# A change to a kernel

A Trainium2 kernel in Tile. Each change is traced through the code before it is run; then its result is given, and at the end why.

## The inputs

From the reference program:

~~~python
D_MODEL = 2048
BATCH = 1
SEQ = 512
DEPTH = 1
HEAD_DIM = 64
A_HEADS = 8
A_WIDTH = A_HEADS * HEAD_DIM
DILATED_PAIRS = ((128, 1), (512, 4), (2048, 16))
B_WIDTH = 512
CONV_WIDTH = 31
C_Q_HEADS = 16
C_KV_HEADS = 2
C_WIDTH = C_Q_HEADS * HEAD_DIM
C_WINDOW = 128
MIX_WIDTH = A_WIDTH + B_WIDTH + C_WIDTH
IN_WIDTHS = (A_WIDTH, A_WIDTH, A_WIDTH,
             B_WIDTH, B_WIDTH,
             C_WIDTH, C_KV_HEADS * HEAD_DIM, C_KV_HEADS * HEAD_DIM)
IN_WIDTH = sum(IN_WIDTHS)
D_FF = -(-(8 * D_MODEL) // (3 * 256)) * 256
BLOCK = 128
EPS = 1e-6
kernel_name = "hybrid_dilated_conformer_swa_sink_block"
_drawn_inputs = setup_inputs
def setup_inputs(seed: int = 0) -> dict:
    key = jax.random.key(seed)
    ks = jax.random.split(key, 17)
    f32 = jnp.float32
    nrm = lambda k, shp: jax.random.normal(k, shp, dtype=f32)
    return {
        "x": nrm(ks[0], (BATCH, SEQ, D_MODEL)),
        "norm1_g": 1.0 + 0.02 * nrm(ks[1], (DEPTH, D_MODEL)),
        "w_in": nrm(ks[2], (DEPTH, D_MODEL, IN_WIDTH)) * D_MODEL ** -0.5,
        "a_q_g": 1.0 + 0.02 * nrm(ks[3], (DEPTH, HEAD_DIM)),
        "a_k_g": 1.0 + 0.02 * nrm(ks[4], (DEPTH, HEAD_DIM)),
        "conv_w": nrm(ks[5], (DEPTH, CONV_WIDTH, B_WIDTH)) * CONV_WIDTH ** -0.5,
        "conv_b": 0.02 * nrm(ks[6], (DEPTH, B_WIDTH)),
        "conv_ln_g": 1.0 + 0.02 * nrm(ks[7], (DEPTH, B_WIDTH)),
        "conv_ln_b": 0.02 * nrm(ks[8], (DEPTH, B_WIDTH)),
        "c_q_g": 1.0 + 0.02 * nrm(ks[9], (DEPTH, HEAD_DIM)),
        "c_k_g": 1.0 + 0.02 * nrm(ks[10], (DEPTH, HEAD_DIM)),
        "c_sinks": 0.5 * nrm(ks[11], (DEPTH, C_Q_HEADS)),
        "w_out": nrm(ks[12], (DEPTH, MIX_WIDTH, D_MODEL)) * MIX_WIDTH ** -0.5,
        "norm2_g": 1.0 + 0.02 * nrm(ks[13], (DEPTH, D_MODEL)),
        "w_gate": nrm(ks[14], (DEPTH, D_MODEL, D_FF)) * D_MODEL ** -0.5,
        "w_up": nrm(ks[15], (DEPTH, D_MODEL, D_FF)) * D_MODEL ** -0.5,
        "w_down": nrm(ks[16], (DEPTH, D_FF, D_MODEL)) * D_FF ** -0.5,
    }
def setup_inputs(seed=0):
    import zlib
    import numpy as np
    out = dict(_drawn_inputs(seed))
    spreads = {}
    factors = {'norm1_g': 6.191,
     'a_q_g': 8.0,
     'a_k_g': 8.0,
     'conv_b': 17.287,
     'conv_ln_g': 35.366,
     'conv_ln_b': 36.42,
     'c_q_g': 8.0,
     'c_k_g': 8.0,
     'c_sinks': 200.0,
     'norm2_g': 12.438}
    for name, (base, spread) in spreads.items():
        noise = np.random.default_rng([zlib.crc32(name.encode()), seed]).standard_normal(out[name].shape)
        drawn = base * np.exp(spread * noise) if base else spread * noise
        out[name] = __import__('jax').numpy.asarray(drawn.astype(out[name].dtype))
    for name, factor in factors.items():
        out[name] = (out[name] * factor).astype(out[name].dtype)
    return out
~~~

## The kernel

This version passes the check below. Parts that the changes do not touch are left out, as marked.

~~~python
from collections import defaultdict
from contextlib import ExitStack
import concourse.bass as bass
import concourse.tile as tile
from concourse import mybir
from concourse._compat import with_exitstack
from concourse.masks import make_identity
F32 = mybir.dt.float32
F32R = mybir.dt.float32r
I32 = mybir.dt.int32
AF = mybir.ActivationFunctionType
ALU = mybir.AluOpType
P = 128
T = 512
NT = T // P
D = 2048
KT = D // P
HD = 64
HALF = (slice(0, HD), slice(HD, 2 * HD))
EPS = 1e-6
BIG = -1.0e30
NF = 44
F_CHUNKS = [44]
N_IN = 30
HEAD4 = 4
TAPS = 31
NB = 4
OUT_ORDER = (list(range(16)), [n + o for n in range(6) for o in (0, 8)] + [6, 7, 14, 15])
TAP_TICKS = 1.72
SQ, VD, TD, EV = 3, 4, 2, 1
C_TICKS = (1, 6, 2, 2, 2, 2, 5, 1, 3)
A_TICKS = (0, 8, 2, 1, 3, 1, 3, 1, 2)
PROJ = ("bu0 bg0 bu1 bg1 cv ck cq0 bu2 cq3 cq1 cq5 bu3 cq2 bg2 cq7 "
        "bg3 ak2 cq4 ak0 av0 cq6 aq0 ak1 av1 aq1 av2 aq2 ak3 av3 aq3").split()
ROWS = "c0 c1 c2 c4 c5 c3 c7 c6 a0 a1 b2 b1 b0 b3 a2 a3".split()
N_SLOTS = 75
RAW_PLAIN = "22b sb 21 22a 11 sa 12".split()
RAW_BUFS = 7
RAW_EARLY = 5
SPLIT_BUFS = 3
X_AHEAD = 8
SPLIT_AHEAD = 2
ORDER = (5, 1, 7, 6, 2, 4, 3)
TH = T // 2
NJ = KT // 2
NP = NF // 2
GU_ORDER = [*range(1, 5), *range(6, NP), 0, 5]
STAY = (0, 5)
_A = [0, 0, 0, 0, 1, 2, 3, 4]
_B = [n + 5 for n in range(8)]
_C = [n + 13 for n in range(8)]
DOWN = [(n, *w) for ab in (zip(_A, _B), zip(_B, _C)) for n, w in enumerate(ab)]
DOWN += [(0, 13, 18), *((n, 13 + n, NP + _A[n]) for n in (3, 2, 1, 4, 5, 6, 7)), (0, 18, NP)]
FROM = [min(w[1] for w in DOWN[t:]) for t in range(len(DOWN))]
UP_TO = [max(end, 21 if n == 0 and 13 <= first else 0) for n, first, end in DOWN]
UP_TO = [max(UP_TO[:t + 1]) for t in range(len(DOWN))]
LAST = {n: t for t, (n, _, _) in enumerate(DOWN)}
FIRST = {n: t for t, (n, _, _) in reversed([*enumerate(DOWN)])}
LAID = (5, 7, 6, 4, 3, 1, 2)
C_G1, C_G2, C_CW, C_CB, C_LG, C_LB, C_QK, C_SINK, C_ALL = 0, 16, 32, 156, 160, 164, 168, 172, 188
class Ticks:
    def __init__(self):
        self.now = 0
        self.due = defaultdict(list)
    def after(self, n, fn, *args):
        self.due[self.now + n].append((fn, args))
    def tick(self):
        for fn, args in self.due.pop(self.now, []):
            fn(*args)
        self.now += 1
    def drain(self):
        while self.due:
            self.tick()
class Heads(dict):
    def __init__(self, shared):
        super().__init__()
        self.shared = shared
    def __missing__(self, key):
        return self.shared[key]
@with_exitstack
def kernel_body(ctx: ExitStack, tc: tile.TileContext, xT, wi, wo, wgu, wd, cst_in, outT):
    nc = tc.nc
    cp = ctx.enter_context(tc.tile_pool(name="consts", bufs=1))
    wp = ctx.enter_context(tc.tile_pool(name="weights", bufs=1))
    sp = ctx.enter_context(tc.tile_pool(name="slots", bufs=N_SLOTS))
    ctx.enter_context(tc.manual_schedule())
    psum = {}
    def open_banks(**pools):
        if psum:
            psum.pop("stack").close()
        psum["stack"] = ctx.enter_context(ExitStack())
        for name, bufs in pools.items():
            psum[name] = psum["stack"].enter_context(
                tc.tile_pool(name=f"{name}{len(pools)}", bufs=bufs, space=bass.MemoryType.PSUM))
    open_banks(banks=8)
    ticks = Ticks()
    def slot(name, dt=F32, cols=T):
        return sp.tile([P, cols], dt, name=name, tag="s")
    def bank(name, cols=T):
        return psum["banks"].tile([P, cols], F32, name=name, tag="b")
    units = [wi[0][:, :T], wi[0][:, T:]] + [wi[u] for u in range(1, 2 * N_IN)]
    units += [wo[2 * n + half] for half in range(2) for n in OUT_ORDER[half]]
    entries, works = [], []
    sums = defaultdict(list)
    first_sum = []
    raws, held = {}, {}
    def take(buf, key, n=1024):
        assert buf not in held
        held[buf] = key
        raws[key] = (wp.tile([P, 1024], F32, name=f"w{key}", tag=f"raw{buf}", bufs=1), n)
        return raws[key][0]
    def drop(key):
        for buf in [b for b, k in held.items() if k == key]:
            held.pop(buf)
        return raws.pop(key)
    for u, unit in enumerate(units):
        entries.append((RAW_PLAIN[u % RAW_BUFS], u, [unit]))
        works.append((u, True, nc.vector))
    def group(name, m, n, blocks):
        key = {k: (k, name) for k in ("11", "12", "21", "22", "s")}
        for k in ("21", "22", "11", "12"):
            entries.append((k + "ab"[m] if k == "22" else k, key[k], blocks[k]))
        u = len(works)
        def add(to, a, b, last=None):
            def go():
                if to == a:
                    out = raws[key[to]][0]
                else:
                    out = take("s" + "ab"[m], key[to], n)
                nc.gpsimd.tensor_add(out[:, :n], raws[key[a]][0][:, :n], raws[key[b]][0][:, :n])
                if last:
                    drop(key[last])
            return go
        sums[u - 4].append(add("s", "21", "22"))
        sums[u - 3].append(add("21", "21", "11"))
# ... lines 136 to 139 left out
    for p in GU_ORDER:
        for m in range(2):
            group(f"{'gu'[m]}{p}", m, 1024, {f"{i + 1}{k + 1}": [wgu[4 * (p + i * NP) + 2 * m + k]]
                                             for i in range(2) for k in range(2)})
    def down_block(n, half, first, end):
        parts = [(first, min(end, NP)), (0, end - NP)] if first < NP else [(first - NP, end - NP)]
        return [bass.AP(tensor=wd.tensor, offset=wd.offset + (n * P * NF + half * NP + a) * P,
                        ap=[[NF * P, P], [1, (b - a) * P]]) for a, b in parts if b > a]
    for t, (n, first, end) in enumerate(DOWN):
        group(f"d{t}", t % 2, (end - first) * P, {f"{i + 1}{k + 1}": down_block(n + 8 * i, k, first, end)
                                                  for i in range(2) for k in range(2)})
    splits, nears = {}, {}
    at = {"entry": 0, "split": 0, "use": 0}
    def pump(limit):
        while at["entry"] < len(entries) and len(raws) < limit and entries[at["entry"]][0] not in held:
            buf, key, parts = entries[at["entry"]]
            t, o = take(buf, key, sum(p.shape[-1] for p in parts)), 0
            for part in parts:
                nc.sync.dma_start(t[:, o:o + part.shape[-1]], part)
                o += part.shape[-1]
            at["entry"] += 1
    def near_of(u, t, n):
        if u not in nears:
            nears[u] = psum["high"].tile([P, 1024], F32R, name=f"wn{u}", tag="h")
            nc.scalar.copy(nears[u][:, :n], t[:, :n])
    def split_up_to(i):
        while at["split"] <= min(i, len(works) - 1):
# ... lines 167 to 169 left out
            hi = wp.tile([P, 1024], F32R, name=f"wh{u}", tag="hi", bufs=SPLIT_BUFS)
            lo = wp.tile([P, 1024], F32R, name=f"wl{u}", tag="lo", bufs=SPLIT_BUFS)
            if eng or "high" not in psum:
                eng = eng or nc.vector
                nc.scalar.copy(hi[:, :n], t[:, :n])
                eng.tensor_sub(lo[:, :n], t[:, :n], hi[:, :n].bitcast(F32))
            else:
                near_of(u, t, n)
                near = nears.pop(u)
                nc.scalar.copy(hi[:, :n], t[:, :n])
                nc.vector.tensor_sub(lo[:, :n], t[:, :n], near[:, :n].bitcast(F32))
            splits[u] = (hi, lo)
            at["split"] += 1
    def sums_now():
        for fn in sums.pop(at["use"], ()):
            fn()
    def next_unit(ahead=SPLIT_AHEAD):
        sums_now()
        u = at["use"]
        at["use"] += 1
        split_up_to(u + ahead)
        pump(RAW_EARLY if u < 20 else RAW_BUFS)
        return splits.pop(u)
    def mm3(out, wh, wl, xh, xl, start, stop):
        nc.tensor.matmul(out, wh, xh, start=start, stop=False)
        nc.tensor.matmul(out, wh, xl, start=False, stop=False)
        nc.tensor.matmul(out, wl, xh, start=False, stop=stop)
    cst = cp.tile([P, C_ALL], F32, name="cst")
    nc.scalar.dma_start(cst, cst_in)
    xs = []
    def load_first(k):
        x = slot(f"x{k}")
        nc.sync.dma_start(x, xT[k])
        xs.append(x)
# ... lines 204 to 208 left out
    nhalf = cp.tile([P, 8], F32, name="nhalf")
    nc.vector.memset(nhalf, -0.5)
    early = cp.tile([P, 1], F32, name="early")
    nc.scalar.activation(early, nhalf[:, :1], AF.Square)
    ident = cp.tile([P, P], F32, name="ident")
    make_identity(nc, ident)
    ones = cp.tile([P, 1], F32, name="ones")
    nc.vector.memset(ones, 1.0)
    bones = cp.tile([P, 2], F32, name="bones")
# ... lines 218 to 220 left out
    def col(i):
        return cst[:, i:i + 1]
    def stat_rows(out, src, rhs):
        for i in range(NT):
            nc.tensor.matmul(out[:, i], src[:, i * P:(i + 1) * P], rhs, start=True, stop=True)
    def spread(src4, name, b=None):
        b = bank(name) if b is None else b
        for i in range(NT):
            nc.tensor.transpose(b[:, i * P:(i + 1) * P], src4[:, i:i + 1].to_broadcast([P, P]), ident)
        return b
    def small(name, cols=NT):
        return cp.tile([P, cols], F32, name=name, tag="small", bufs=24)
# ... lines 233 to 235 left out
    gqk = cp.tile([P, 2], F32, name="gqk")
    nsink = cp.tile([P, 16], F32, name="nsink")
    di = slot("di", I32)
    nc.gpsimd.iota(di, pattern=[[-1, T]], base=3 * P, channel_multiplier=1)
    di2 = slot("di2", I32)
    nc.gpsimd.iota(di2[:, :2 * P], pattern=[[-1, 2 * P]], base=P, channel_multiplier=1)
    def masks():
        df, m4, r = slot("df"), slot("m4", I32), slot("r")
        nc.vector.tensor_copy(df, di)
        nc.vector.tensor_single_scalar(m4, di, 3, op=ALU.bitwise_and)
        nc.vector.tensor_scalar(r, m4, 0.0, None, op0=ALU.is_equal)
        nc.vector.scalar_tensor_tensor(mult_a, df, 128.0, r, op0=ALU.is_le, op1=ALU.add)
        nc.vector.tensor_single_scalar(m4, di, 15, op=ALU.bitwise_and)
        nc.vector.tensor_scalar(r, m4, 0.0, None, op0=ALU.is_equal)
        nc.vector.tensor_add(mult_a, mult_a, r)
        nc.vector.scalar_tensor_tensor(mult_a, df, 0.0, mult_a, op0=ALU.is_ge, op1=ALU.mult)
        nc.vector.tensor_scalar(bias_a, mult_a, 0.0, BIG, op0=ALU.is_equal, op1=ALU.mult)
        nc.vector.tensor_copy(df[:, :2 * P], di2[:, :2 * P])
        nc.vector.tensor_scalar(r[:, :2 * P], df[:, :2 * P], 127.0, None, op0=ALU.is_le)
        nc.vector.scalar_tensor_tensor(r[:, :2 * P], df[:, :2 * P], 0.0, r[:, :2 * P], op0=ALU.is_ge, op1=ALU.mult)
        nc.vector.tensor_scalar(bias_c, r[:, :2 * P], 0.0, BIG, op0=ALU.is_equal, op1=ALU.mult)
        for i in range(2):
            nc.vector.scalar_tensor_tensor(gqk[:, i:i + 1], col(C_QK + 2 * i), 8.0, col(C_QK + 2 * i + 1),
                                           op0=ALU.mult, op1=ALU.mult)
        nc.vector.tensor_scalar(nsink, cst[:, C_SINK:C_SINK + 16], -1.0, None, op0=ALU.mult)
    h_hi, h_lo = [], []
    ssum = slot("ssum")
    def scaled(x, g, tag, k):
        hi, lo = slot(f"{tag}h{k}", F32R), slot(f"{tag}l{k}", F32R)
        nc.scalar.activation(hi, x, AF.Copy, scale=g)
        nc.vector.scalar_tensor_tensor(lo, x, g, hi.bitcast(F32), op0=ALU.mult, op1=ALU.subtract)
        return hi, lo
    def add_square(acc, x, k, tag, eng=nc.gpsimd):
        if k == 0:
            nc.scalar.activation(acc, x, AF.Square)
        else:
            sq = slot(f"{tag}{k}")
            nc.scalar.activation(sq, x, AF.Square)
            eng.tensor_add(acc, acc, sq)
    def token_scale(acc, n, name, b=None):
        b = bank(name, NT) if b is None else b
        stat_rows(b[:, :, None], acc, ones)
        v, r = small(name + "v"), small(name + "r")
        nc.vector.tensor_scalar(v, b, 1.0 / n, EPS, op0=ALU.mult, op1=ALU.add)
        nc.gpsimd.tensor_tensor(r, v, nhalf[:, :NT], op=ALU.pow)
        return v, r
    g4 = [bank(f"in{j}") for j in range(HEAD4)]
    h_hl = {}
    for k in range(2):
        h_hl[k] = scaled(xs[k], col(C_G1 + k), "h", k)
        split_up_to(k)
    pump(RAW_EARLY)
    add_square(ssum, xs[0], 0, "sq")
    for k in range(KT):
        if k < 2 or k % 2 == 0:
            wh, wl = next_unit()
            o = 0
        if k + X_AHEAD < KT:
            load_first(k + X_AHEAD)
        if k + 2 < KT:
            h_hl[k + 2] = scaled(xs[k + 2], col(C_G1 + k + 2), "h", k + 2)
        if k + 1 < KT:
            add_square(ssum, xs[k + 1], k + 1, "sq")
        hi, lo = h_hl.pop(k)
        h_hi.append(hi)
        h_lo.append(lo)
        for j in range(HEAD4):
            mm3(g4[j], wh[:, o:o + P], wl[:, o:o + P], hi, lo, k == 0, k == KT - 1)
            o += P
    xs = None
    c64 = cp.tile([P, NT], F32, name="c64")
    r1b = slot("r1b")
    v1, r1 = token_scale(ssum, D, "n1")
    nc.vector.tensor_scalar(c64, v1, HD * EPS, None, op0=ALU.mult)
    masks()
    def project(name):
        b = bank(name)
        for half in range(2):
            wh, wl = next_unit()
            for kk in range(8):
                k = 8 * half + kk
                s = slice(kk * P, (kk + 1) * P)
                mm3(b, wh[:, s], wl[:, s], h_hi[k], h_lo[k], k == 0, k == KT - 1)
                if kk % 2 == 1:
                    ticks.tick()
        return b
    def spread_r1():
        b = spread(r1, "r1s")
        nc.scalar.copy(r1b, b)
    hconv, yconv = {}, {}
    def glu(j, bu, bg):
        t = slot(f"bg{j}")
        nc.vector.tensor_mul(t, bg, r1b)
        nc.scalar.activation(t, t, AF.Sigmoid)
        u = slot(f"bu{j}")
        nc.vector.tensor_mul(u, bu, r1b)
        nc.gpsimd.tensor_mul(u, u, t)
        hconv[j] = u
    def tap(j, i):
        w = TAPS - 1 - i
        c = col(C_CW + j * TAPS + w)
        if i == 0:
            yconv[j] = slot(f"y{j}")
            nc.vector.tensor_scalar(yconv[j], hconv[j], c, col(C_CB + j), op0=ALU.mult, op1=ALU.add)
        else:
            nc.vector.scalar_tensor_tensor(yconv[j][:, i:], hconv[j][:, :T - i], c, yconv[j][:, i:],
                                           op0=ALU.mult, op1=ALU.add)
        if i == TAPS - 1:
            hconv.pop(j)
    ln = {}
    def ln_sum():
        s = slot("lns")
        nc.vector.tensor_add(s, yconv[0], yconv[1])
        nc.vector.tensor_add(s, s, yconv[2])
        nc.vector.tensor_add(s, s, yconv[3])
        ln["s"] = s
    def ln_mean():
        b = bank("lnm", NT)
        stat_rows(b[:, :, None], ln.pop("s"), ones)
        ln["mu"] = small("mu")
        nc.vector.tensor_scalar(ln["mu"], b, 1.0 / 512, None, op0=ALU.mult)
    def ln_center():
        b = spread(ln["mu"], "mus")
        for j in range(NB):
            nc.vector.tensor_sub(yconv[j], yconv[j], b)
    def ln_square():
        ln["s"] = slot("lnv")
        for j in range(NB):
            add_square(ln["s"], yconv[j], j, "lq", nc.vector)
    def ln_var():
        ln["r"] = token_scale(ln.pop("s"), 512, "lv")[1]
    def ln_out(mix):
        b = spread(ln["r"], "lrs")
        for j in range(NB):
            nc.vector.tensor_mul(yconv[j], yconv[j], b)
        for j in range(NB):
            nc.scalar.activation(yconv[j], yconv[j], AF.Silu, bias=col(C_LB + j), scale=col(C_LG + j))
            mix[f"b{j}"] = yconv[j]
    def head_scales(b, name, then):
        raw = slot(name + "raw")
        nc.scalar.copy(raw, b)
        def flip():
            b2 = bank(name + "f")
            for i in range(NT):
                nc.tensor.transpose(b2[:, i * P:(i + 1) * P], raw[:, i * P:(i + 1) * P], ident)
            ticks.after(1, square, b2)
        def square(b2):
            sq = slot(name + "sq")
            nc.scalar.activation(sq, b2, AF.Square)
            ticks.after(1, total, sq)
        def total(sq):
            v = cp.tile([P, NT, 2], F32, name=name + "v", tag="hsv", bufs=3)
            nc.vector.tensor_reduce(v.rearrange("p a b -> p (a b)"), sq.rearrange("p (a b) -> p a b", b=HD),
                                    axis=mybir.AxisListType.X, op=ALU.add)
            nc.vector.tensor_add(v, v, c64[:, :, None].to_broadcast([P, NT, 2]))
            ticks.after(1, power, v)
        def power(v):
            r = cp.tile([P, NT, 2], F32, name=name + "r", tag="hsr", bufs=4)
            nc.gpsimd.tensor_tensor(r, v, nhalf.rearrange("p (a b) -> p a b", b=2), op=ALU.pow)
            then(r)
        ticks.after(SQ, flip)
        return raw
    def do_q(box, b, name):
        def then(r):
            box["rq"] = r
        raw = head_scales(b, name, then)
        box["q at"] = ticks.now + SQ + 4
        q = box["q"] = [slot(f"{name}{h}", F32R) for h in range(2)]
        def high():
            hi = slot(f"{name}hi", F32R)
            nc.scalar.copy(hi, raw)
            ticks.after(1, low, hi)
        def low(hi):
            lo = slot(f"{name}lo", F32R)
            nc.vector.tensor_sub(lo, raw, hi.bitcast(F32))
            for h in range(2):
                nc.sync.dma_start(q[h][HALF[h]].bitcast(F32), hi[HALF[h]].bitcast(F32))
                nc.sync.dma_start(q[h][HALF[1 - h]].bitcast(F32), lo[HALF[h]].bitcast(F32))
        ticks.after(1, high)
    def do_k(box, b, name, gi):
        def then(r):
            ticks.after(2, widen, r)
# ... lines 418 to 420 left out
        def widen(r):
            wide = slot(name + "wide")
            nc.scalar.copy(wide.rearrange("p (a b c) -> p a b c", a=NT, b=2),
                           r[:, :, :, None].to_broadcast([P, NT, 2, HD]))
            ticks.after(1, flip, wide)
        def flip(wide):
            b2 = bank(name + "t")
            for i in range(NT):
                nc.tensor.transpose(b2[:, i * P:(i + 1) * P], wide[:, i * P:(i + 1) * P], ident)
            ticks.after(1, scale, b2)
        def scale(b2):
            for h in range(2):
                both.append(slot(f"{name}{h}"))
                nc.vector.scalar_tensor_tensor(both[h][HALF[h]], raw[HALF[h]], gqk[HALF[h], gi:gi + 1], b2[HALF[h]],
                                               op0=ALU.mult, op1=ALU.mult)
            ticks.after(1, twin)
        def twin():
            for h in range(2):
                nc.sync.dma_start(both[h][HALF[1 - h]], both[h][HALF[h]])
            ticks.after(TD, high)
        def high():
            box["k"] = [(slot(f"{name}h{h}", F32R), slot(f"{name}l{h}", F32R)) for h in range(2)]
            for h in range(2):
                nc.scalar.copy(box["k"][h][0], both[h])
            ticks.after(1, low)
        def low():
            for h, (hi, lo) in enumerate(box["k"]):
                nc.vector.tensor_sub(lo, both[h], hi.bitcast(F32))
    def do_v(box, b, name):
        vs = slot(name + "s")
        nc.vector.tensor_mul(vs, b, r1b)
        def flip():
            b2 = bank(name + "t")
            for i in range(NT):
                nc.tensor.transpose(b2[:, i * P:(i + 1) * P], vs[:, i * P:(i + 1) * P], ident)
            ticks.after(1, high, b2.rearrange("p (a b c) -> p a b c", a=NT, b=2))
        def high(src):
            box["v"] = [slot(f"{name}{h}", F32R).rearrange("p (a b c) -> p a b c", a=NT, b=2) for h in range(2)]
            for h in range(2):
                nc.scalar.copy(box["v"][h][:, :, h], src[:, :, h])
            ticks.after(1, low, src)
        def low(src):
            for h, v in enumerate(box["v"]):
                nc.vector.tensor_sub(v[:, :, 1 - h], src[:, :, h], v[:, :, h].bitcast(F32))
        box["v at"] = ticks.now + VD + 3
        ticks.after(VD, flip)
    UNITS = {
# ... lines 468 to 470 left out
    TBANKS = {
# ... lines 472 to 475 left out
    def attention(kind, box, mix, mi, heads):
# ... lines 477 to 482 left out
        def head(h):
            es = {}
            d = cp.tile([P, 4, NT], F32, name=f"{name}d{h}", tag="soft", bufs=6)
            mx, nm, den, rd = (d[:, i] for i in range(4))
            banks = {}
            def scores(u):
                q = box["q"][h]
                kh, kl = box["k"][h]
                b = banks[u] = bank(f"{name}s{h}{u}")
                for i, k0, n, o in us[u]:
                    qs, ks = slice(i * P, (i + 1) * P), slice(k0, k0 + n)
                    nc.tensor.matmul(b[:, o:o + n], q[:, qs], kh[:, ks], start=True, stop=False)
                    nc.tensor.matmul(b[:, o:o + n], q[:, qs], kl[:, ks], start=False, stop=True)
            def top(u):
                b, rq = banks[u], box["rq"]
                s = slice(us[u][0][0], us[u][-1][0] + 1)
                for i, k0, n, o in reversed(us[u]):
                    nc.vector.tensor_tensor_reduce(b[:, o:o + n], b[:, o:o + n], mask[:, mw - n:],
                                                   op0=ALU.add, op1=ALU.max, scale=1.0, scalar=-3.0e38,
                                                   accum_out=mx[:, i:i + 1])
                nc.vector.scalar_tensor_tensor(nm[:, s], mx[:, s], -1.0, rq[:, s, h], op0=ALU.mult, op1=ALU.mult)
                if kind == "c":
                    nc.vector.tensor_scalar(nm[:, s], nm[:, s], nsink[:, heads[h]:heads[h] + 1], None, op0=ALU.min)
            def exps(u):
                b, rq = banks.pop(u), box["rq"]
                e = es[u] = slot(f"{name}e{h}{u}")
                s = slice(us[u][0][0], us[u][-1][0] + 1)
                for i, k0, n, o in us[u]:
                    acc = dict(accum_out=den[:, i:i + 1]) if kind == "c" else {}
                    nc.scalar.activation(e[:, o:o + n], b[:, o:o + n], AF.Exp, bias=nm[:, i:i + 1],
                                         scale=rq[:, i, h:h + 1], **acc)
                if kind == "c":
                    nc.scalar.activation(mx[:, s], nm[:, s], AF.Exp, bias=col(C_SINK + heads[h]))
            def norm(u):
                e = es[u]
                s = slice(us[u][0][0], us[u][-1][0] + 1)
                if kind == "c":
                    nc.vector.tensor_add(den[:, s], den[:, s], mx[:, s])
                else:
                    for i, k0, n, o in us[u]:
                        nc.vector.scalar_tensor_tensor(e[:, o:o + n], e[:, o:o + n], 1.0, mult_a[:, T - n:],
                                                       op0=ALU.mult, op1=ALU.mult, accum_out=den[:, i:i + 1])
                nc.vector.reciprocal(rd[:, s], den[:, s])
                for i, k0, n, o in us[u]:
                    nc.gpsimd.tensor_scalar(e[:, o:o + n], e[:, o:o + n], rd[:, i:i + 1], None, op0=ALU.mult)
            ph, pl = {}, {}
            def block(i, j):
                for u, un in enumerate(us):
                    for ii, k0, n, o in un:
                        if ii == i:
                            f = o + j * P - k0
                            return es[u][:, f:f + P]
            def flip(t):
                b = bank(f"{name}t{h}{t}")
                o = 0
                for j, i0, i1 in TBANKS[kind][t]:
                    for i in range(i0, i1 + 1):
                        nc.tensor.transpose(b[:, o:o + P], block(i, j), ident)
                        o += P
                ticks.after(ev, high, t, b, o)
            def high(t, b, o):
                ph[t] = slot(f"{name}ph{h}{t}", F32R)
                nc.scalar.copy(ph[t][:, :o], b[:, :o])
                ticks.after(EV, low, t, b, o)
            def low(t, b, o):
                pl[t] = slot(f"{name}pl{h}{t}", F32R)
                nc.vector.tensor_sub(pl[t][:, :o], b[:, :o], ph[t][:, :o].bitcast(F32))
            def weigh():
                b = bank(f"{name}o{h}")
                vals = box["v"][h]
                first = True
                for t, tb in enumerate(TBANKS[kind]):
                    o = 0
                    for j, i0, i1 in tb:
# ... lines 557 to 565 left out
            def out_high(b):
                if h == 0:
                    st["mix"] = slot(f"mix_{mi}")
                nc.scalar.copy(st["mix"][HALF[h]], b[HALF[1 - h]])
                ticks.after(EV, out_rows, b)
            def out_rows(b):
                m = st["mix"]
                nc.vector.tensor_add(m[HALF[h]], m[HALF[h]], b[HALF[h]])
                if h == 1:
                    mix[mi] = m
                    if late:
                        ticks.after(1, split_mix, mi)
            at_v = (len(us) - 1) * step + s1 + sx + s2 + fl + len(TBANKS[kind]) - 1 + ev + EV + we
            t0 = max(ticks.now + ready, head_at[0], box["q at"] - s1, box["k at"], box["v at"] - at_v)
            head_at[0] = t0 + every
            t0 -= ticks.now
            for u in range(len(us)):
                tu = t0 + u * step
                ticks.after(tu, scores, u)
                ticks.after(tu + s1, top, u)
                ticks.after(tu + s1 + sx, exps, u)
                ticks.after(tu + s1 + sx + s2, norm, u)
            for t in range(len(TBANKS[kind])):
                ticks.after(t0 + (len(us) - 1) * step + s1 + sx + s2 + fl + t, flip, t)
            ticks.after(t0 + at_v, weigh)
        head(0)
        head(1)
    mix, late = {}, []
    m_hi, m_lo = {}, {}
    def split_mix(name):
        if name not in m_hi:
            m = mix.pop(name)
            hi, lo = slot(f"mh_{name}", F32R), slot(f"ml_{name}", F32R)
            nc.scalar.copy(hi, m)
            nc.vector.tensor_sub(lo, m, hi.bitcast(F32))
            m_hi[name], m_lo[name] = hi, lo
    ticks.after(1, spread_r1)
    ticks.after(2, glu, 0, g4[0], g4[1])
    ticks.after(2, glu, 1, g4[2], g4[3])
    g4 = None
    taps = [(j, i) for j in range(NB) for i in range(TAPS)]
    for n, (j, i) in enumerate(taps):
        ticks.after(3 + int(n * TAP_TICKS), tap, j, i)
    t_ln = 4 + int(len(taps) * TAP_TICKS)
    ticks.after(t_ln, ln_sum)
    ticks.after(t_ln + 2, ln_mean)
    ticks.after(t_ln + 4, ln_center)
    ticks.after(t_ln + 6, ln_square)
    ticks.after(t_ln + 9, ln_var)
    ticks.after(t_ln + 12, ln_out, mix)
    shared = {}
    boxes = {"c": shared}
    part = {}
    for name in PROJ[HEAD4:]:
        kind, what, j = name[0], name[1], name[2:]
        if name == PROJ[-1]:
            for n, row in enumerate(ROWS[:2]):
                ticks.after(4 + n, split_mix, row)
        b = project(name)
        if kind == "b":
            part[what + j] = b
            if what == "g":
                ticks.after(0, glu, int(j), part.pop("u" + j), part.pop("g" + j))
            continue
        if kind == "c":
            box = Heads(shared) if j else shared
        else:
            box = boxes.setdefault(j, {})
        if what == "k":
            do_k(box, b, name, 1 if kind == "c" else 0)
        elif what == "v":
            do_v(box, b, name)
        else:
            do_q(box, b, name)
        if what == "q":
            if kind == "a":
                boxes.pop(j)
            attention(kind, box, mix, kind + j, (int(j), int(j) + 8) if kind == "c" else None)
    b = box = boxes = shared = None
    x2 = {}
    ssum2 = slot("ssum2")
    xr = {}
    def load_x(i):
        if i < KT:
            n = OUT_ORDER[0][i]
            xr[n] = slot(f"xr{n}")
            nc.sync.dma_start(xr[n], xT[n])
    ops = {}
    x2d = {n: tc.dram_tile([P, T], F32, name=f"x2d{n}") for n in range(KT)}
    def halves(t):
        return t[:, :TH], t[:, TH:]
    def operand(q, j, src):
        t = ops[q, j] = slot(f"h{q}_{j}", F32R)
        hi, lo = halves(t)
        nc.scalar.copy(hi, src)
        nc.vector.tensor_sub(lo, src, hi.bitcast(F32))
    h2, tops = {}, {}
    def residual(n, b, half):
        if half == 0:
            t = x2[n] = xr.pop(n)
            nc.vector.tensor_add(t, t, b)
            return
        t = x2[n]
        nc.vector.tensor_add(t, t, b)
        nc.sync.dma_start(x2d[n], t)
        if n < KT - 1:
            ticks.after(0, scale_x2, n)
        else:
            scale_x2(n)
    def scale_x2(n):
        t = x2.pop(n)
        h2[n], sq = slot(f"h2_{n}"), slot(f"sr{n}")
        nc.scalar.activation(h2[n], t, AF.Copy, scale=col(C_G2 + n))
        nc.scalar.activation(sq if n else ssum2, t, AF.Square)
        if n < KT - 1:
            ticks.after(1, add_x2, n, sq)
        else:
            add_x2(n, sq)
    def add_x2(n, sq):
        j = n % NJ
        eng = nc.gpsimd if n < KT - 2 else nc.vector
        if n < NJ:
            tops[j] = slot(f"ta{j}")
            (h11, h12), n1 = halves(h2[j]), tops[j][:, :TH]
            eng.tensor_sub(n1, h11, h12)
            ticks.after(1, operands, j, (1, h11), (5, n1))
        else:
            (h11, h12), (h21, h22) = halves(h2.pop(j)), halves(h2.pop(n))
            ta, tb = tops.pop(j), slot(f"tb{j}")
            n3, (n2, n4) = ta[:, TH:], halves(tb)
            eng.tensor_sub(n3, h12, h22)
            eng.tensor_sub(n2, n3, h11)
            eng.tensor_add(n4, n2, h21)
            soon = n < KT - 1
            ticks.after(soon, operands, j, (7, n3), (6, n2), (2, h21))
            ticks.after(1 + soon, operands, j, (4, n4), (3, h22))
        if n == NJ - 1:
            ticks.after(4, nc.vector.tensor_add, ssum2, ssum2, sq)
        elif n:
            ticks.after(1 if eng is nc.gpsimd else 2, eng.tensor_add, ssum2, ssum2, sq)
    def operands(j, *made):
        for q, src in made:
            operand(q, j, src)
    def split_rows(k):
        for name in ROWS[k:k + 3]:
            if name in mix:
                split_mix(name)
    def first_two(*ns):
        two = [(bank(f"o0_{n}"), *next_unit(SPLIT_AHEAD - i)) for i, n in enumerate(ns)]
        for k in range(8):
            row = ROWS[k]
            while row not in m_hi and row not in mix:
                ticks.tick()
            split_rows(k)
            s = slice(k * P, (k + 1) * P)
            for b, wh, wl in two:
                mm3(b, wh[:, s], wl[:, s], m_hi[row], m_lo[row], k == 0, k == 7)
            ticks.tick()
        for i, n in enumerate(ns):
            residual(n, two[i][0], 0)
            load_x(i + 2)
    load_x(0)
    load_x(1)
    late.append(True)
    for half in range(2):
        for i, n in enumerate(OUT_ORDER[half]):
            if half == 0 and i < 2:
                if i == 0:
                    first_two(*OUT_ORDER[0][:2])
                continue
            if half == 1 and i == 2:
                ticks.drain()
                b = None
                open_banks(banks=4, high=2)
            b = bank(f"o{half}_{n}")
            wh, wl = next_unit()
            if half == 1 and i == KT - 1:
                first_sum.pop()()
            for kk in range(8):
                k = 8 * half + kk
                row = ROWS[k]
                while row not in m_hi and row not in mix:
                    ticks.tick()
                split_rows(k)
                s = slice(kk * P, (kk + 1) * P)
                mm3(b, wh[:, s], wl[:, s], m_hi[row], m_lo[row], kk == 0, kk == 7)
                if kk % 4 == 3 or i == 0 or (half == 1 and n == KT - 1 and kk % 2):
                    ticks.tick()
            if half == 1 and i == KT - 1:
                for u in range(at["split"], at["split"] + 2):
                    near_of(u, *raws[works[u][0]])
            residual(n, b, half)
            if half == 0:
                load_x(i + 2)
                if i >= 8 and ROWS[i] in mix:
                    split_mix(ROWS[i])
        for row in ROWS[8 * half:8 * half + 8]:
            if half == 0:
                m_hi.pop(row), m_lo.pop(row)
    m_hi = m_lo = r1b = mult_a = bias_a = bias_c = None
    r2b = cp.tile([P, 3 * TH], F32, name="r2b")
    R_12, R_21, R_1, R_2 = r2b[:, :T], r2b[:, TH:], r2b[:, :TH], r2b[:, TH:T]
    n2 = {}
    outs = [bank(f"out{i}") for i in range(4)]
    def norm2a():
        n2["b"] = psum["high"].tile([P, 1024], F32, name="n2s", tag="h")
        n2["r"] = token_scale(ssum2, D, "n2", n2["b"][:, :NT])[1]
    def norm2b():
        b = spread(n2["r"], "r2s", n2.pop("b")[:, T:])
        nc.scalar.copy(R_12, b)
        nc.scalar.copy(r2b[:, T:], b[:, :TH])
    acts = {}
    od = {p: tc.dram_tile([P, 7 * T], F32, name=f"od{p}") for p in range(NP)}
    evacs, extras = [], []
    flip = [1]
    def run(queue):
        for fn, *args in queue.pop(0) if queue else ():
            fn(*args)
    def later(n, fn, *args, queue=evacs):
        while len(queue) <= n:
            queue.append([])
        queue[n].append((fn, *args))
    class Block:
        def __init__(self, name, m):
            self.name = name
            self.banks = dict(zip((5, 1, 7, 6), outs if m == 0 else (outs[3], outs[1], outs[2], outs[0])))
            self.banks.update({3: self.banks[5], 4: self.banks[7], 2: self.banks[1]})
        def multiply(self, q, w, xs, first=0, last=True):
            wh, wl = w
            b = self.banks[q]
            at = [(x, slice(j * P, (j + 1) * P)) for j, x in enumerate(xs, first)]
            begin = first == 0 and q in (5, 1, 6, 7)
            for low in ((0, 1) if flip[0] else (1, 0)):
# ... lines 799 to 806 left out
        def both(self, q, out):
            nc.vector.tensor_reduce(out, self.banks[q].rearrange("p (a b) -> p b a", a=2),
                                    axis=mybir.AxisListType.X, op=ALU.add)
        def add(self, q, out, first=None, sign=nc.vector.tensor_add):
            main, rest = halves(self.banks[q])
            sign(out, out if first is None else first, main)
            sign(out, out, rest)
    class Wide(Block):
        def __init__(self, p, m, gate):
            super().__init__(f"{'gu'[m]}{p}", m)
            self.p, self.gate = p, gate
        def done(self, q):
# ... lines 819 to 826 left out
            elif q == 6:
                self.add(6, self.u2, self.u1)
                nc.gpsimd.tensor_sub(self.r[:, :TH], self.r[:, :TH], self.u2)
            elif q == 2:
                self.both(2, self.r[:, TH:])
                self.finish(self.r, self.gate and self.gate.r)
            elif q == 4:
                c21 = self.l[:, TH:]
                main, rest = halves(self.banks[4])
                nc.vector.tensor_sub(c21, main, self.u2)
                nc.vector.tensor_add(c21, c21, rest)
# ... lines 838 to 845 left out
        def finish(self, t, gate):
            nc.gpsimd.tensor_mul(t, t, gate if gate is not None else R_21)
            if gate is None:
                later(0, nc.scalar.activation, t, t, AF.Silu, queue=extras)
                later(1, nc.gpsimd.tensor_mul, t, t, R_21, queue=extras)
        def sums1(self):
            self.gate = None
            self.ta, self.tb = slot(f"{self.name}ta"), slot(f"{self.name}tb")
            (c12, c21), (c22, c11), (n1, n3) = halves(self.l), halves(self.r), halves(self.ta)
            nc.gpsimd.tensor_sub(n1, c11, c12)
            nc.gpsimd.tensor_sub(n3, c12, c22)
        def sums2(self):
            (c12, c21), (c22, c11) = halves(self.l), halves(self.r)
            (n1, n3), (n2, n4) = halves(self.ta), halves(self.tb)
            nc.gpsimd.tensor_sub(n2, n3, c11)
            nc.gpsimd.tensor_add(n4, n2, c21)
        def piece(self, at, src):
            n = src.shape[-1] // TH
            near = psum["high"].tile([P, 1024], F32R, name=f"{self.name}n{at}", tag="h")[:, :n * TH]
# ... lines 865 to 875 left out
        def piece1(self):
            self.piece(0, self.ta)
        def piece2(self):
            self.piece(2, self.tb)
            self.ta = self.tb = None
        def piece3(self):
            self.piece(4, self.r)
        def piece4(self):
            self.piece(6, self.l[:, TH:])
            self.l = self.r = None
    y = {}
    yd = {n: tc.dram_tile([P, T], F32, name=f"yd{n}") for n in range(KT)}
    def load_y(t):
        if t < len(DOWN):
            k = DOWN[t][0]
            for n in (k, k + 8):
                if t > FIRST[k]:
                    y[t, n] = slot(f"y{t}_{n}")
                    nc.sync.dma_start(y[t, n], yd[n])
                if t == LAST[k]:
                    x2[n] = slot(f"x2_{n}")
                    nc.sync.dma_start(x2[n], x2d[n])
    class Down(Block):
        def __init__(self, t):
            super().__init__(f"d{t}", t % 2)
            self.n = DOWN[t][0]
            self.out = outT if t == LAST[self.n] else yd
            self.tail = t == len(DOWN) - 1
            self.first = t == FIRST[self.n]
            pair = (self.n, self.n + 8)
            self.y1, self.y2 = [slot(f"y{t}_{n}") if self.first else y.pop((t, n)) for n in pair]
            if t == LAST[self.n]:
                for n, into in zip(pair, (self.y1, self.y2)):
                    later(1, nc.gpsimd.tensor_add, into, into, x2.pop(n), queue=extras)
        def store(self, n, t, cols):
            def go():
                nc.sync.dma_start(self.out[n][:, cols], t[:, cols])
            if self.tail:
                go()
            else:
                later(0, go, queue=extras)
        def done(self, q):
            one, two = slice(0, TH), slice(TH, T)
            if q == 1:
                self.u = slot(f"{self.name}u")
                self.u1, self.u2 = halves(self.u)
                self.both(1, self.u1)
            elif q == 7:
                if self.first:
                    self.both(7, self.y2[:, two])
                else:
                    self.add(7, self.y2[:, two])
                self.add(5, self.y2[:, two], sign=nc.vector.tensor_sub)
            elif q == 6:
                self.add(6, self.u2, self.u1)
                nc.gpsimd.tensor_sub(self.y2[:, two], self.y2[:, two], self.u2)
                if not self.first:
                    nc.gpsimd.tensor_sub(self.y2[:, one], self.y2[:, one], self.u2)
                    nc.gpsimd.tensor_add(self.y1[:, two], self.y1[:, two], self.u2)
                    self.u = self.u1 = self.u2 = None
                self.store(self.n + 8, self.y2, two)
            elif q != 5:
                t, n, cols = {2: (self.y1, self.n, one), 4: (self.y2, self.n + 8, one), 3: (self.y1, self.n, two)}[q]
                out = t[:, cols]
                if not self.first:
# ... lines 941 to 946 left out
                else:
                    main, rest = halves(self.banks[q])
                    nc.vector.tensor_sub(out, main, self.u2)
                    nc.vector.tensor_add(out, out, rest)
                self.store(n, t, cols)
    def load_act(q, pairs):
        for j in pairs:
            if j in STAY or (q, j) in acts:
                continue
            acts[q, j] = slot(f"a{q}_{j}", F32R)
            at = LAID.index(q)
            nc.sync.dma_start(acts[q, j].bitcast(F32), od[j % NP][:, at * T:(at + 1) * T])
    blk = gate = None
    for g in range(2 * NP + len(DOWN)):
# ... lines 961 to 965 left out
        else:
            n, first, end = DOWN[t]
            blk = Down(t)
        for i, q in enumerate(ORDER):
            sums_now()
            run(evacs)
            w = next_unit()
            if g == 0 and ticks.due:
                for first in (0, NJ // 2):
# ... lines 975 to 984 left out
            if t == -1:
                for j in range(NJ):
                    ops.pop((q, j))
                if i < len(ORDER) - 2:
                    later(1 if i < len(ORDER) - 3 else 3, load_act, ORDER[i + 2], range(*DOWN[0][1:]), queue=extras)
            elif 0 <= t < len(DOWN) - 1:
                for j in range(FROM[t], FROM[t + 1]):
                    acts.pop((q, j))
                later(1, load_act, q, range(UP_TO[t], UP_TO[t + 1]), queue=extras)
            if t >= -1 and i == 3:
# ... lines 995 to 1000 left out
def _layout(i):
# ... lines 1002 to 1006 left out
    at = {"a": {"q": 0, "k": 512, "v": 1024}, "b": {"u": 1536, "g": 2048}, "c": {"k": 3584, "v": 3712}}
    tiles = []
    for name in PROJ:
        kind, what, j = name[0], name[1], int(name[2:] or 0)
        if kind + what == "cq":
            o = 2560 + HD * j
            tiles.append([*range(o, o + HD), *range(o + 8 * HD, o + 9 * HD)])
        else:
            o = at[kind][what] + P * j
            tiles.append(range(o, o + P))
    cols = np.concatenate([np.asarray(list(t)) for t in tiles])
    w = w[:, :, cols].reshape(KT, P, N_IN, P)
    head = w[:, :, :HEAD4].reshape(8, 2, P, HEAD4, P).transpose(0, 2, 1, 3, 4).reshape(8, P, 1024)
    rest = w[:, :, HEAD4:].reshape(2, 8, P, N_IN - HEAD4, P).transpose(3, 0, 2, 1, 4).reshape(-1, P, 1024)
    wi = np.concatenate([head, rest])
    rows = []
    for name in ROWS:
        kind, j = name[0], int(name[1:])
        if kind == "c":
            o = 1024 + HD * j
# ... lines 1027 to 1032 left out
    gu = [f[n][0].reshape(2, 8, P, NF, P).transpose(3, 0, 2, 1, 4) for n in ("w_gate", "w_up")]
    wgu = np.ascontiguousarray(np.stack(gu, axis=1)).reshape(4 * NF, P, 1024)
    wd, at = [], 0
    for n in F_CHUNKS:
        part = f["w_down"][0][at * P:(at + n) * P].reshape(n, P, KT, P)
        wd.append(part.transpose(2, 1, 0, 3).reshape(-1))
        at += n
    wd = np.concatenate(wd).reshape(NF * P, D)
    def per_channel(v, n):
        return v.reshape(n, P).T
    def per_dim(v):
        return np.tile(v, 2)[:, None]
# ... lines 1045 to 1051 left out
    assert cst.shape == (P, C_ALL)
    return {"xT": xT, "wi": wi, "wo": wo, "wgu": wgu, "wd": wd, "cst": np.ascontiguousarray(cst)}
def kernel(**inputs):
    import numpy as np
# ... lines 1056 to 1059 left out
    args = [nc.dram_tensor(n, a.shape, mybir.dt.from_np(a.dtype), kind="ExternalInput").ap()
            for n, a in arrays.items()]
    out = nc.dram_tensor("out_T", (KT, P, T), F32, kind="ExternalOutput").ap()
    with tile.TileContext(nc) as tc:
        kernel_body(tc, *args, out)
    r = run_bass_kernel_spmd(nc, [arrays], core_ids=[0])
    got = r.results[0]["out_T"].reshape(D, T)
    return np.ascontiguousarray(got.T).reshape(1, T, D)
~~~

## The check

Each version is built for the chip and then run in the instruction-level simulator with its race detector on. The run must end, and the outputs must be finite and agree with the reference within bounds. A version can fail by a data race, a semaphore race, a deadlock, NaN or inf, wrong values, a read of memory that it has not written, or a refusal by the build. The simulator fills memory that was never written with NaN and refuses most reads of bytes that still belong to an earlier tile. Tile gives a tile its slot at its first write; tiles of one tag take their slots in the order in which the code first writes them, while other ready work may be reordered; a deadlock over slots is found when the kernel is built.

## Change 1, to the kernel above

~~~diff
--- before.py
+++ after.py
@@ -34,6 +34,7 @@
         "bg3 ak2 cq4 ak0 av0 cq6 aq0 ak1 av1 aq1 av2 aq2 ak3 av3 aq3").split()
 ROWS = "c0 c1 c2 c4 c5 c3 c7 c6 a0 a1 b2 b1 b0 b3 a2 a3".split()
 N_SLOTS = 75
+COLUMN_BANKS = 3
 RAW_PLAIN = "22b sb 21 22a 11 sa 12".split()
 RAW_BUFS = 7
 RAW_EARLY = 5
@@ -86,18 +87,21 @@
     ctx.enter_context(tc.manual_schedule())
     psum = {}
     def open_banks(**pools):
-        if psum:
+        if "stack" in psum:
             psum.pop("stack").close()
         psum["stack"] = ctx.enter_context(ExitStack())
         for name, bufs in pools.items():
             psum[name] = psum["stack"].enter_context(
                 tc.tile_pool(name=f"{name}{len(pools)}", bufs=bufs, space=bass.MemoryType.PSUM))
-    open_banks(banks=8)
+    psum["tiles"] = ctx.enter_context(tc.tile_pool(name="tiles", bufs=COLUMN_BANKS, space=bass.MemoryType.PSUM))
+    open_banks(banks=8 - COLUMN_BANKS)
     ticks = Ticks()
     def slot(name, dt=F32, cols=T):
         return sp.tile([P, cols], dt, name=name, tag="s")
     def bank(name, cols=T):
         return psum["banks"].tile([P, cols], F32, name=name, tag="b")
+    def column(name):
+        return psum["tiles"].tile([P, T], F32, name=name, tag="c")
     units = [wi[0][:, :T], wi[0][:, T:]] + [wi[u] for u in range(1, 2 * N_IN)]
     units += [wo[2 * n + half] for half in range(2) for n in OUT_ORDER[half]]
     entries, works = [], []
@@ -279,7 +283,7 @@
         nc.vector.tensor_scalar(v, b, 1.0 / n, EPS, op0=ALU.mult, op1=ALU.add)
         nc.gpsimd.tensor_tensor(r, v, nhalf[:, :NT], op=ALU.pow)
         return v, r
-    g4 = [bank(f"in{j}") for j in range(HEAD4)]
+    g4 = [(column if j < COLUMN_BANKS - 1 else bank)(f"in{j}") for j in range(HEAD4)]
     h_hl = {}
     for k in range(2):
         h_hl[k] = scaled(xs[k], col(C_G1 + k), "h", k)
@@ -309,7 +313,7 @@
     nc.vector.tensor_scalar(c64, v1, HD * EPS, None, op0=ALU.mult)
     masks()
     def project(name):
-        b = bank(name)
+        b = column(name)
         for half in range(2):
             wh, wl = next_unit()
             for kk in range(8):
@@ -323,14 +327,14 @@
         b = spread(r1, "r1s")
         nc.scalar.copy(r1b, b)
     hconv, yconv = {}, {}
-    def glu(j, bu, bg):
+    def glu_u(j, bu):
+        u = hconv[j] = slot(f"bu{j}")
+        nc.vector.tensor_mul(u, bu, r1b)
+    def glu(j, bg):
         t = slot(f"bg{j}")
         nc.vector.tensor_mul(t, bg, r1b)
         nc.scalar.activation(t, t, AF.Sigmoid)
-        u = slot(f"bu{j}")
-        nc.vector.tensor_mul(u, bu, r1b)
-        nc.gpsimd.tensor_mul(u, u, t)
-        hconv[j] = u
+        nc.gpsimd.tensor_mul(hconv[j], hconv[j], t)
     def tap(j, i):
         w = TAPS - 1 - i
         c = col(C_CW + j * TAPS + w)
@@ -600,8 +604,9 @@
             nc.vector.tensor_sub(lo, m, hi.bitcast(F32))
             m_hi[name], m_lo[name] = hi, lo
     ticks.after(1, spread_r1)
-    ticks.after(2, glu, 0, g4[0], g4[1])
-    ticks.after(2, glu, 1, g4[2], g4[3])
+    for j in range(2):
+        ticks.after(2, glu_u, j, g4[2 * j])
+        ticks.after(2, glu, j, g4[2 * j + 1])
     g4 = None
     taps = [(j, i) for j in range(NB) for i in range(TAPS)]
     for n, (j, i) in enumerate(taps):
@@ -615,7 +620,6 @@
     ticks.after(t_ln + 12, ln_out, mix)
     shared = {}
     boxes = {"c": shared}
-    part = {}
     for name in PROJ[HEAD4:]:
         kind, what, j = name[0], name[1], name[2:]
         if name == PROJ[-1]:
@@ -623,9 +627,7 @@
                 ticks.after(4 + n, split_mix, row)
         b = project(name)
         if kind == "b":
-            part[what + j] = b
-            if what == "g":
-                ticks.after(0, glu, int(j), part.pop("u" + j), part.pop("g" + j))
+            ticks.after(0, glu if what == "g" else glu_u, int(j), b)
             continue
         if kind == "c":
             box = Heads(shared) if j else shared
@@ -698,7 +700,7 @@
             eng.tensor_add(n4, n2, h21)
             soon = n < KT - 1
             ticks.after(soon, operands, j, (7, n3), (6, n2), (2, h21))
-            ticks.after(1 + soon, operands, j, (4, n4), (3, h22))
+            ticks.after(2, operands, j, (4, n4), (3, h22))
         if n == NJ - 1:
             ticks.after(4, nc.vector.tensor_add, ssum2, ssum2, sq)
         elif n:
@@ -711,7 +713,7 @@
             if name in mix:
                 split_mix(name)
     def first_two(*ns):
-        two = [(bank(f"o0_{n}"), *next_unit(SPLIT_AHEAD - i)) for i, n in enumerate(ns)]
+        two = [(column(f"o0_{n}"), *next_unit(SPLIT_AHEAD - i)) for i, n in enumerate(ns)]
         for k in range(8):
             row = ROWS[k]
             while row not in m_hi and row not in mix:
@@ -736,8 +738,8 @@
             if half == 1 and i == 2:
                 ticks.drain()
                 b = None
-                open_banks(banks=4, high=2)
-            b = bank(f"o{half}_{n}")
+                open_banks(banks=4 - COLUMN_BANKS, high=2)
+            b = column(f"o{half}_{n}")
             wh, wl = next_unit()
             if half == 1 and i == KT - 1:
                 first_sum.pop()()
@@ -766,7 +768,7 @@
     r2b = cp.tile([P, 3 * TH], F32, name="r2b")
     R_12, R_21, R_1, R_2 = r2b[:, :T], r2b[:, TH:], r2b[:, :TH], r2b[:, TH:T]
     n2 = {}
-    outs = [bank(f"out{i}") for i in range(4)]
+    outs = [(column if i < COLUMN_BANKS else bank)(f"out{i}") for i in range(4)]
     def norm2a():
         n2["b"] = psum["high"].tile([P, 1024], F32, name="n2s", tag="h")
         n2["r"] = token_scale(ssum2, D, "n2", n2["b"][:, :NT])[1]
~~~

### Trace

1. The hunks in order.
- `COLUMN_BANKS = 3`: new constant.
- `open_banks`: the close is now guarded by `"stack" in psum`. A new PSUM pool `tiles` (bufs=3) is entered on `ctx`, outside the closable stack. The first `banks` pool has 5 slots.
- `column(name)`: a [128, 512] fp32 tile, tag "c", from `tiles`.
- `g4`: in0 and in1 come from `column`, in2 and in3 from `bank`.
- `project`: the accumulator moves to tag "c".
- `glu` is split into `glu_u(j, bu)` and `glu(j, bg)`; `hconv[j]` is set in `glu_u`.
- Head scheduling: `glu_u` then `glu` at tick 2, j = 0, 1.
- `part` is removed; each "b" projection is read at the next tick.
- `operands` for (4, n4), (3, h22): delay `1 + soon` becomes 2.
- `first_two` and the output projection use `column`; the second `open_banks` has banks=1, high=2.
- `outs`: out0..2 in "c", out3 in "b".

2. PSUM space. The Trainium skill, "PSUM — Partial Sum Buffer", gives 8 banks of 2 KiB per partition. [128, 512] fp32 is 2048 bytes, one bank. Phase one: 3 + 5 = 8. Phase two: 3 + 1 + 2 × ([128, 1024] × 4 bytes = 2 banks) = 8. The guard is needed because `psum` already holds "tiles" at the first call, and it is there. `tiles` is opened before the stack, so closing stays nested. Space fits exactly.

3. Does the one-slot `banks` pool of phase two suffice? After `open_banks(banks=1, high=2)` the projection uses `column`. `norm2a` passes its own `b` to `token_scale`, `norm2b` passes its own to `spread`. `ticks.drain()` runs before the reopening, so no attention bank is pending. The only printed `bank` call left is out3. `outs` takes three "c" slots; out0..2 follow o1_7, o1_14, o1_15, each freed by the add in `residual`, which needs nothing from `outs`. This closes on the printed lines.

4. Head phase, tag "b", 5 slots. Writes in order: in2, in3, n1 (`token_scale`), r1s (tick 1). Four live at most. in2 and in3 are read at tick 2 by `glu_u(1)` and `glu(1)`, after `nc.scalar.copy(r1b, b)` at tick 1, so `r1b` is written before its first read. Tag "c": in0, in1, then cv takes the third slot. ck needs in0 freed, whose reader `glu_u(0)` is emitted at tick 2, inside project(cv). No cycle.

5. Ticks per projection: `kk % 2 == 1` gives 4 per half, 8 per project. cv spans ticks 0-7, ck 8-15, cq0 16-23, bu2 24-31, cq3 32-39, cq1 40-47, cq5 48-55, bu3 56-63, cq2 64-71, bg2 72-79, cq7 80-87, bg3 88-95. Projection p reuses the "c" slot of p−3. Readers of `b`: `do_v` multiplies at once; `head_scales` copies `raw` at once; `glu_u`/`glu` read at the first tick of the next project. Part of `do_k` is left out. Every printed reader is emitted two projections before the slot is wanted again.

6. Does `glu(j)` find `hconv[j]` written, and precede the taps? j=2: `glu_u` at tick 32, `glu` at tick 80. tap(2,0) has n=62: 3 + int(106.64) = 109. j=3: `glu_u` at 64, `glu` at 96; tap(3,0), n=93: 3 + int(159.96) = 162. j=0: both at 2, tap at 3. `hconv.pop(j)` happens at the last tap, later. The product (bu·r1b)·sigmoid(bg·r1b) is unchanged. The PSUM reads stay on `nc.vector` with one PSUM input; `nc.gpsimd.tensor_mul` touches SBUF only. Values hold.

7. SBUF slots, tag "s", 75. bu2 now lives from tick 32 rather than 80, bu3 from 64 rather than 96: up to two more slots in that window, in the original place held in PSUM. Live there, among others: h_hi/h_lo 32, r1b, hconv, yconv, k and v of "c" (6), and q, raw, e, ph, pl per head. The attention total cannot be formed, since `UNITS`, `TBANKS` and the head of `attention` are left out. At ticks 64-79 fewer long-lived tiles exist than later (mix tiles, four yconv, "a" k/v accumulate afterwards), and from tick 96 the occupancy equals the old one. A shortage is possible, not shown.

8. Can five "b" slots deadlock in attention? Under `tc.manual_schedule()` a matmul wanting a sixth bank stalls TensorE until an earlier bank is read; a cycle arises if that reader is emitted behind work depending on the stalled matmul. Before, 8 banks held the current projection plus parked bu2 (ticks 24-80) and bu3 (56-96). At ticks 72-80 that was bu2, bu3, bg2: three banks, leaving five, with "c" heads in flight. So five sufficed there by count. In the "a" phase the old code left about 7 (one projecting, briefly two); now 5. Lifetimes from printed lines: `head_scales` flip bank 1 tick, `do_k` flip 1 tick, `do_v` flip 2 ticks, score banks s1+sx ticks, transpose banks ev+EV, output bank a few ticks. How many overlap depends on the unpacking of `A_TICKS` and on `UNITS`, which are left out. Slots come from a free pool, so only the simultaneous count matters; ln banks (ticks 219-229) live within one tick, being written and read in the same function. No printed line forces six at once.

9. `first_two`: o0_0 and o0_1 hold two "c" slots while `ticks.tick()` runs the last attention. aq3 holds the third and is already copied to `raw`. o0_0 follows ak3, o0_1 follows av3, both read earlier. Attention in those ticks has all five "b" slots, against six before. o0_2 then takes aq3's slot.

10. The `operands` delay. For n < 15, soon = 1 and 1 + soon = 2: unchanged. For n = 15 the delay goes from 1 to 2 ticks, so ops[4,7] and ops[3,7] are made one tick later. `add_x2(15)` runs directly, after the last projection tick; later ticks come from the block under `if g == 0 and ticks.due:`, whose body is left out. In the same call `ticks.after(2, eng.tensor_add, ssum2, ssum2, sq)` is already due at +2, so that tick is run. `ORDER` = (5, 1, 7, 6, 2, 4, 3) uses q=4 and q=3 sixth and seventh. The sources n4 and h22 stay referenced through the due list. The new entry precedes the `ssum2` add in the same tick, adding two ScalarE copies and two VectorE subtractions ahead of it, with no dependency on it.

11. Bank conflicts. Each "c" tile is a whole bank, and the accumulation flags of `mm3` (`k == 0`, `kk == 0`) are untouched, so each reuse begins with start=True, which clears the written-bits of that bank. Tile orders cross-engine accesses per tile and releases a slot after all accessors.

12. Weighing. No fault is certain. Space is exactly 8 banks in both phases, `hconv[j]` is written before `glu` and the taps, and the delayed operands are consumed last. The remaining risk is a build-time slot deadlock: five "b" banks in the "a" attention, then two extra "s" slots; both depend on left-out lines. The riskiest new access is reuse of the three "c" slots, closed by `ticks.after(0, glu if what == "g" else glu_u, int(j), b)`, which stops bu2 and bu3 from being parked. The forecast is a pass, with deadlock as the alternative.

Verdict before the run: it passes the check (chance of passing: 66 in 100).

### Result

The version passed the check.

## Why change 1 passed

A near version deadlocked:

~~~text
DeadlockException: Deadlock detected!
Tile cv_544 (needed by I-551, InstMatmult from kernel.py::198) is waiting for a slot of tag 'c' of pool 'tiles' (bufs=3); all of that tag's slots are held by in0_125, in1_126, in2_127.
Tile w19_667 (needed by I-668, InstDMACopy from kernel.py::162) is waiting for a slot of tag 'rawsa' of pool 'weights' (bufs=1); all of that tag's slots are held by w12_352.
If the tiles on a line above must be live at the same time, raise bufs= for their tag or give some of them another tag.
  line 1067, in kernel: with tile.TileContext(nc) as tc:
~~~

From that version to this one:

~~~diff
--- before.py
+++ after.py
@@ -284,5 +284,5 @@
         nc.gpsimd.tensor_tensor(r, v, nhalf[:, :NT], op=ALU.pow)
         return v, r
-    g4 = [(column if j < COLUMN_BANKS else bank)(f"in{j}") for j in range(HEAD4)]
+    g4 = [(column if j < COLUMN_BANKS - 1 else bank)(f"in{j}") for j in range(HEAD4)]
     h_hl = {}
     for k in range(2):
@@ -328,12 +328,12 @@
         nc.scalar.copy(r1b, b)
     hconv, yconv = {}, {}
-    def glu(j, bu, bg):
+    def glu_u(j, bu):
+        u = hconv[j] = slot(f"bu{j}")
+        nc.vector.tensor_mul(u, bu, r1b)
+    def glu(j, bg):
         t = slot(f"bg{j}")
         nc.vector.tensor_mul(t, bg, r1b)
         nc.scalar.activation(t, t, AF.Sigmoid)
-        u = slot(f"bu{j}")
-        nc.vector.tensor_mul(u, bu, r1b)
-        nc.gpsimd.tensor_mul(u, u, t)
-        hconv[j] = u
+        nc.gpsimd.tensor_mul(hconv[j], hconv[j], t)
     def tap(j, i):
         w = TAPS - 1 - i
@@ -605,6 +605,7 @@
             m_hi[name], m_lo[name] = hi, lo
     ticks.after(1, spread_r1)
-    ticks.after(2, glu, 0, g4[0], g4[1])
-    ticks.after(2, glu, 1, g4[2], g4[3])
+    for j in range(2):
+        ticks.after(2, glu_u, j, g4[2 * j])
+        ticks.after(2, glu, j, g4[2 * j + 1])
     g4 = None
     taps = [(j, i) for j in range(NB) for i in range(TAPS)]
@@ -620,5 +621,4 @@
     shared = {}
     boxes = {"c": shared}
-    part = {}
     for name in PROJ[HEAD4:]:
         kind, what, j = name[0], name[1], name[2:]
@@ -628,7 +628,5 @@
         b = project(name)
         if kind == "b":
-            part[what + j] = b
-            if what == "g":
-                ticks.after(0, glu, int(j), part.pop("u" + j), part.pop("g" + j))
+            ticks.after(0, glu if what == "g" else glu_u, int(j), b)
             continue
         if kind == "c":
~~~

The tight place was the three slots of tag "c" at the start of `project`. With `j < COLUMN_BANKS - 1` only in0 and in1 sit in "c", so `b = column(name)` for cv finds a free slot. The near version used `j < COLUMN_BANKS`: in0, in1 and in2 held all three slots, as the message lists, and the matmul of cv (I-551) waited.

The rule, from the message and the code: under `tc.manual_schedule()`, where all slots of its tag are held, a tile that needs a slot waits until a holder's last access, so that access must not depend on work issued behind the waiting instruction. The first cv matmul is written before any `ticks.tick()`. in0, in1 and in2 are read at tick 2 by `glu`, which needs `r1b`. `r1b` comes from the TensorE transposes of `spread_r1` at tick 1, written after four `mm3` calls of cv. Under `tc.manual_schedule()` those transposes likely stay behind the blocked matmul; the message names the holders, not this chain. The w19 line is likely a consequence: stalled matmuls free no split buffers, so w12 is never consumed.

In the original kernel `open_banks(banks=8)` had a slot each for in0..in3, n1, cv and r1s, seven tiles. In this version ck can take the slot of in0 or in1, both read at tick 2, before ck is written. For the near version the build found the deadlock, so no program existed.

On a chip. No chip run of this version is shown, and a pass in the simulator leaves that open.

The trace in hindsight. Step 4 decided it: cv takes the third "c" slot and in0's reader runs at tick 2, inside project(cv). It did not note that one more head tile in "c" closes a cycle.

True: step 7, "bu2 now lives from tick 32 rather than 80, bu3 from 64 rather than 96: up to two more slots". The spans 32-80 and 64-96 overlap at ticks 64-80, which gives the two slots; the excess ends at 96. Step 10, "uses q=4 and q=3 sixth and seventh" holds. False in step 10: "adding two ScalarE copies and two VectorE subtractions ahead of it"; at the old delay of 1 tick these were already written ahead of the `ssum2` add, which is due at 2. Step 12 credits the `ticks.after(0, glu if what == "g" else glu_u, int(j), b)` line with closing the reuse of the "c" slots; the deadlock in the message is removed by the `g4` line, and the run shown does not test the other line alone. Step 9, "o0_2 then takes aq3's slot" was a guess; slots come from a free pool.

Steps 7, 8 and 10 rested on left-out lines. The pass settles their doubts for the build and simulator: five "b" banks and 75 slots suffice.

To carry over. When PSUM tiles move to a small pool of their own under a manual schedule, count the tiles of that tag live at each first write. Where all slots are held, check that a holder's last access does not depend on TensorE work written after the matmul that waits.
